# A change to a kernel

A Trainium2 kernel in raw Bass. Each change is traced through the code before it is run; then its result is given, and at the end why.

## The inputs

From the reference program:

~~~python
D_MODEL = 1024
BATCH = 1
SEQ = 512
DEPTH = 2
CHUNK = 64
LEFT_CHUNKS = 8
BAND = LEFT_CHUNKS + 1
N_HEADS = 16
HEAD_DIM = D_MODEL // N_HEADS
D_ATT = N_HEADS * HEAD_DIM
REL_CLIP = 128
N_REL = 2 * REL_CLIP + 1
D_RNN = ((4 * D_MODEL // 3 + 127) // 128) * 128
RNN_BLOCKS = 16
RNN_BLOCK_DIM = D_RNN // RNN_BLOCKS
CONV_WIDTH = 4
LRU_C = 8.0
D_FF = ((8 * D_MODEL // 3 + 127) // 128) * 128
EPS = 1e-6
IN_SPLITS = (D_RNN, 2 * D_RNN, 2 * D_RNN + D_ATT, 2 * D_RNN + 2 * D_ATT,
             2 * D_RNN + 3 * D_ATT, 2 * D_RNN + 3 * D_ATT + D_MODEL)
D_IN = 2 * D_RNN + 3 * D_ATT + 2 * D_MODEL
kernel_name = "hybrid_rglru_chunkattn_macaron"
_drawn_inputs = setup_inputs
def setup_inputs(seed: int = 0) -> dict:
    key = jax.random.key(seed)
    ks = jax.random.split(key, 32)
    nrm = lambda k, shape, scale: jax.random.normal(k, shape, jnp.float32) * scale
    gain = lambda k, shape: 1.0 + 0.02 * jax.random.normal(k, shape, jnp.float32)
    u = jax.random.uniform(ks[9], (DEPTH, D_RNN), jnp.float32, minval=0.9, maxval=0.999)
    a0 = u ** (1.0 / LRU_C)
    return {
        "x": nrm(ks[0], (BATCH, SEQ, D_MODEL), 1.0),
        "norm_ffn1": gain(ks[1], (DEPTH, D_MODEL)),
        "ffn1_w_gate": nrm(ks[2], (DEPTH, D_MODEL, D_FF), D_MODEL ** -0.5),
        "ffn1_w_up": nrm(ks[3], (DEPTH, D_MODEL, D_FF), D_MODEL ** -0.5),
        "ffn1_w_down": nrm(ks[4], (DEPTH, D_FF, D_MODEL), D_FF ** -0.5),
        "norm_mix": gain(ks[5], (DEPTH, D_MODEL)),
        "w_in": nrm(ks[6], (DEPTH, D_MODEL, D_IN), D_MODEL ** -0.5),
        "gate_bias": nrm(ks[7], (DEPTH, 2 * D_MODEL), 0.01),
        "conv_w": nrm(ks[8], (DEPTH, CONV_WIDTH, D_RNN), CONV_WIDTH ** -0.5),
        "conv_b": nrm(ks[10], (DEPTH, D_RNN), 0.01),
        "rg_w_a": nrm(ks[11], (DEPTH, RNN_BLOCKS, RNN_BLOCK_DIM, RNN_BLOCK_DIM), RNN_BLOCK_DIM ** -0.5),
        "rg_b_a": nrm(ks[12], (DEPTH, D_RNN), 0.01),
        "rg_w_x": nrm(ks[13], (DEPTH, RNN_BLOCKS, RNN_BLOCK_DIM, RNN_BLOCK_DIM), RNN_BLOCK_DIM ** -0.5),
        "rg_b_x": nrm(ks[14], (DEPTH, D_RNN), 0.01),
        "rg_lambda": jnp.log(a0) - jnp.log1p(-a0),
        "w_up_a": nrm(ks[15], (DEPTH, D_RNN, D_MODEL), D_RNN ** -0.5),
        "q_gain": gain(ks[16], (DEPTH, HEAD_DIM)),
        "k_gain": gain(ks[17], (DEPTH, HEAD_DIM)),
        "rel_table": nrm(ks[18], (DEPTH, N_HEADS, N_REL), 0.1),
        "w_up_b": nrm(ks[19], (DEPTH, D_ATT, D_MODEL), D_ATT ** -0.5),
        "w_out": nrm(ks[20], (DEPTH, D_MODEL, D_MODEL), D_MODEL ** -0.5),
        "norm_ffn2": gain(ks[21], (DEPTH, D_MODEL)),
        "ffn2_w_gate": nrm(ks[22], (DEPTH, D_MODEL, D_FF), D_MODEL ** -0.5),
        "ffn2_w_up": nrm(ks[23], (DEPTH, D_MODEL, D_FF), D_MODEL ** -0.5),
        "ffn2_w_down": nrm(ks[24], (DEPTH, D_FF, D_MODEL), D_FF ** -0.5),
    }
def setup_inputs(seed=0):
    import zlib
    import numpy as np
    out = dict(_drawn_inputs(seed))
    spreads = {}
    factors = {'norm_ffn1': 4.392,
     'norm_mix': 5.79,
     'gate_bias': 8.0,
     'rg_b_a': 23.293,
     'rg_b_x': 8.0,
     'q_gain': 8.0,
     'k_gain': 8.0,
     'rel_table': 7.362,
     'norm_ffn2': 4.984,
     'conv_b': 3.129}
    for name, (base, spread) in spreads.items():
        noise = np.random.default_rng([zlib.crc32(name.encode()), seed]).standard_normal(out[name].shape)
        drawn = base * np.exp(spread * noise) if base else spread * noise
        out[name] = __import__('jax').numpy.asarray(drawn.astype(out[name].dtype))
    for name, factor in factors.items():
        out[name] = (out[name] * factor).astype(out[name].dtype)
    return out
~~~

## The kernel

This version passes the check below. Parts that the changes do not touch are left out, as marked.

~~~python
from contextlib import ExitStack
import numpy as np
import concourse.bass as bass
from concourse import mybir
F32, F32R = mybir.dt.float32, mybir.dt.float32r
ACT, ALU = mybir.ActivationFunctionType, mybir.AluOpType
P = 128
D, S, DEPTH = 1024, 512, 2
HEADS, HD, CHUNK = 16, 64, 64
REL_CLIP, CONV, LRU_C, EPS = 128, 4, 8.0, 1e-6
RNN = ((4 * D // 3 + P - 1) // P) * P
RB = RNN // 16
FF = ((8 * D // 3 + P - 1) // P) * P
KD, KR, KF, KS = D // P, RNN // P, FF // P, S // P
PAIR = 2 * P
TURNS = FF // PAIR
SLOTS, AHEAD = 4, 3
CW = 4 * PAIR
XR0, YR0, Q0 = 0, RNN, 2 * RNN
K0, V0, G0 = Q0 + D, Q0 + 2 * D, Q0 + 3 * D
BANDS = [(m, g, k) for m in range(KR) for g in range(2) for k in (m - 1, m, m + 1) if 0 <= k < KR]
BPC = CW // P
RG_CHUNKS = -(-len(BANDS) // BPC)
G8 = [(0, 4), (4, 8)]
G22 = [(0, 4), (4, 8), (8, 12), (12, 16), (16, 20), (20, 22)]
G11A = [(0, 4), (4, 8), (8, 11)]
G11B = [(0, 3), (3, 6), (6, 9), (9, 11)]
UP_A = [G11A, G11A, G11B, G11B]
XR_CHUNKS = (KR // 2) * len(G8) + 1
FFN_CHUNKS = TURNS * 4 + (KD // 2) * len(G22)
MIX_CHUNKS = 2 * XR_CHUNKS + RG_CHUNKS + sum(map(len, UP_A)) + 2 * KD + 2 * KD + KD + KD + KD
CHUNKS = 2 * FFN_CHUNKS + MIX_CHUNKS
BEFORE_ATTENTION = FFN_CHUNKS + MIX_CHUNKS - 3 * KD
PAR, NPAR = {}, 0
# ... lines 35 to 38 left out
RELW = 2 * REL_CLIP + 1
RELPAD = 3 * P - 1
RELROW = 5 * P
SCRATCH = 2048
LINE = 512
SMALL_END = 200
TURNED = [(0, KS * P, (0,)), (KS * P, KS * P, (1, 3)), (2 * KS * P, 2 * P, (2,))]
LATE, EARLY = (3, 2), (1, 0)
BANDS_HELD = 3
HALF_LN2 = 0.5 * float(np.log(2.0))
TINY = 1e-37
PER_TURN = {"hi_made": 4, "lo_made": 4, "chunk_begun": 4, "for_dve": 4, "silu_made": 2, "to_split": 2,
            "split_hi": 2, "split_lo": 2,
            **{f"bank_read{b}": 1 for b in range(4)}, **{f"raw_loaded{s}": 16 for s in range(SLOTS)}}
PER_LAYER = {
    "hi_made": CHUNKS, "lo_made": CHUNKS, "chunk_begun": CHUNKS, "for_act": 57, "for_dve": 147,
    "silu_made": 4 * TURNS,
    "square_made": 3 * KD + 2 * KD, "square_used": 3 * KD + 2 * KD, "square_split": 2 * KD, "rstd_made": 3,
    "to_split": 3 * KD + 4 * TURNS + KR + KD, "split_hi": 106, "split_lo": 98,
    "conv_begun": KR, "gated": KR, "tanh_made": KR, "logs_made": KR, "diff_made": KR, "drive_made": KR,
    "conv_step": 2 * KR, "scan_step": 2 * KR, "soft_step": 18, "lam_exp": 1, "decay_made": 1,
    "gelu_made": KR, "qk_made": 2 * KD, "qk_rstd": 2 * KD, "band_masked": 1,
    "scored": HEADS * KS, "exp_made": HEADS * KS, "inv_made": HEADS, "late_prob": HEADS * 2, "early_prob": HEADS * 2,
    "turned0": KD * 3, "turned1": KD * 3, "heads_out": KD, "gb_made": KD, "gb_act": KD,
    "bank_read0": 47, "bank_read1": 46, "bank_read2": 55, "bank_read3": 55,
    "bank_read4": 48, "bank_read5": 46, "bank_read6": 27, "bank_read7": 27,
    **{f"raw_loaded{s}": 16 * CHUNKS // SLOTS for s in range(SLOTS)},
    **{f"band_loaded{n}": 32 * len(range(n, HEADS, BANDS_HELD)) for n in range(BANDS_HELD)}, "par_loaded": 16}
class Count:
    def __init__(self, start):
        self.n, self.loops = start, {}
    def value(self):
        v = self.n
        for reg, per in self.loops.values():
            v = reg * per + v
        return v
class Counts:
    def __init__(self, sems, starts):
        self.names = {id(s): n for n, s in sems.items()}
        self.all = {n: Count(starts.get(n, 0)) for n in sems}
        self.open = {}
    def step(self, sem, by=1):
        self.all[self.names[id(sem)]].n += by
    def made(self, sem, by=1):
        self.step(sem, by)
        return by
    def now(self, sem, back=0):
        self.step(sem, -back)
        v = self.all[self.names[id(sem)]].value()
        self.step(sem, back)
        return v
    def next(self, sem, by=1):
        self.step(sem, by)
        return self.now(sem)
    def enter(self, kind, table, reg, first=0):
        self.open[kind] = (table, first, {n: c.n for n, c in self.all.items()})
        for n, c in self.all.items():
            c.loops[kind] = (reg, table.get(n, 0))
            c.n -= first * table.get(n, 0)
    def leave(self, kind, passes):
        table, first, before = self.open.pop(kind)
        for n, c in self.all.items():
            per = table.get(n, 0)
            made = c.n + first * per - before[n]
            assert made in (0, per), (kind, n, made, per)
            c.n = before[n] + made * (passes - first)
            del c.loops[kind]
def trunk(nc, x_in, w_gate1, w_up1, w_down1, w_in, rg_band, w_up_a, w_up_b, w_out, w_gate2, w_up2, w_down2,
          params, rel_rev, first_gain, out):
    rel_rows = nc.dram_tensor("rel_rows", (DEPTH * HEADS, RELROW), F32)
    rel_band = nc.dram_tensor("rel_band", (DEPTH * HEADS, P, S), F32)
    ctx = ExitStack()
    with ctx:
        def sb(name, shape, dt=F32):
            return ctx.enter_context(nc.sbuf_tensor(name, shape, dt))
        def sem(name):
            return ctx.enter_context(nc.semaphore(name))
# ... lines 116 to 128 left out
        whi, wlo = sb("whi", [P, SLOTS, CW], F32R), sb("wlo", [P, SLOTS, CW], F32R)
# ... lines 130 to 133 left out
        def views(*parts):
            made = []
            with ExitStack() as scope:
                for n, (name, shape, dt) in enumerate(parts):
                    made.append(scope.enter_context(nc.sbuf_tensor(name, shape, dt)))
            return made
        R = KR * S
        act_hi, act_lo, gate, _ = views(("act_hi", [P, KF, S], F32R), ("act_lo", [P, KF, S], F32R),
                                        ("gate", [P, 2, S], F32), ("pad_f", [P, 2048 - 8], F32))
        u, u_hi, u_lo, r = views(("u", [P, KR, S], F32), ("u_hi", [P, KR, S], F32R), ("u_lo", [P, KR, S], F32R),
                                 ("r", [P, KR, S], F32))
        _, scan, y = views(("pad_a", [P, R], F32), ("scan", [P, KR, S], F32), ("y", [P, KR, S], F32))
        ya_hi, _, ya_lo = views(("ya_hi", [P, KR, S], F32R), ("pad_b", [P, 2 * R], F32), ("ya_lo", [P, KR, S], F32R))
        TRI, N = P * (KS * (KS + 1) // 2), KD * S
# ... lines 148 to 152 left out
        _, m_hi, m_lo = views(("pad_h", [P, 4 * N], F32), ("m_hi", [P, KD, S], F32R), ("m_lo", [P, KD, S], F32R))
# ... lines 154 to 159 left out
        bias_of = [tmp[:, 0, :], tmp[:, 1, :], band2[:, :]]
        ps = ctx.enter_context(nc.psum_tensor("ps", [P, 8, S], F32))
        hi_made, lo_made, chunk_begun = sem("hi_made"), sem("lo_made"), sem("chunk_begun")
        raw_loaded = [sem(f"raw_loaded{s}") for s in range(SLOTS)]
        for_act, for_dve = sem("for_act"), sem("for_dve")
        bank_read = [sem(f"bank_read{b}") for b in range(8)]
        silu_made = sem("silu_made")
        square_made, square_used, rstd_made = sem("square_made"), sem("square_used"), sem("rstd_made")
        square_split = sem("square_split")
        to_split, split_hi, split_lo = sem("to_split"), sem("split_hi"), sem("split_lo")
        conv_begun, conv_step, gated, tanh_made = sem("conv_begun"), sem("conv_step"), sem("gated"), sem("tanh_made")
        logs_made, diff_made, drive_made = sem("logs_made"), sem("diff_made"), sem("drive_made")
        scan_step, soft_step = sem("scan_step"), sem("soft_step")
        lam_exp, decay_made = sem("lam_exp"), sem("decay_made")
        gelu_made, qk_made, qk_rstd = sem("gelu_made"), sem("qk_made"), sem("qk_rstd")
        scored, exp_made, inv_made = sem("scored"), sem("exp_made"), sem("inv_made")
        late_prob, early_prob = sem("late_prob"), sem("early_prob")
        turned, heads_out = [sem(f"turned{e}") for e in range(2)], sem("heads_out")
        gb_made, gb_act = sem("gb_made"), sem("gb_act")
        band_masked = sem("band_masked")
        band_loaded = [sem(f"band_loaded{n}") for n in range(BANDS_HELD)]
        par_loaded = sem("par_loaded")
        counted = {
            "hi_made": hi_made, "lo_made": lo_made, "chunk_begun": chunk_begun, "for_act": for_act,
            "silu_made": silu_made, "for_dve": for_dve, "square_made": square_made, "square_used": square_used, "square_split": square_split,
            "rstd_made": rstd_made,
            "to_split": to_split, "split_hi": split_hi, "split_lo": split_lo, "conv_begun": conv_begun,
            "conv_step": conv_step, "gated": gated, "tanh_made": tanh_made, "logs_made": logs_made,
            "diff_made": diff_made, "drive_made": drive_made, "scan_step": scan_step, "soft_step": soft_step,
            "lam_exp": lam_exp, "decay_made": decay_made, "gelu_made": gelu_made, "qk_made": qk_made,
            "qk_rstd": qk_rstd, "scored": scored, "exp_made": exp_made, "inv_made": inv_made,
            "late_prob": late_prob, "early_prob": early_prob, "heads_out": heads_out,
            "gb_made": gb_made, "gb_act": gb_act,
            "band_masked": band_masked, "par_loaded": par_loaded,
# ... lines 194 to 202 left out
        STARTS = {"lo_made": SLOTS}
        def counts(**starts):
            return Counts(counted, {**STARTS, **starts})
        def mix_bank(n):
            return 2 + n % 6
        XR_T, RG_T, YR_T, G_T, UA_T, QK_T = np.cumsum([0, KR, 2 * KR, KR, KD, KD]).tolist()
        V_BANKS = [2, 3, 4, 5, 6, 7, 4, 5]
        UB_T, OUT_T = 0, KD
        def score_bank(e, i):
            return 2 * e + i % 2
        TURN_BANK, OUT_BANK, GB_BANK = (4, 5), 6, 7
        block = ctx.enter_context(nc.Block())
        @block.sync
        def _(sp):
            C = counts(lo_made=0)
            place = [0]
            def load(src, shape):
                s = place[0] % SLOTS
                place[0] += 1
                sp.wait_ge(lo_made, C.next(lo_made))
                n = int(np.prod(shape))
                dst = raw[:, s, 0:n].rearrange("p (a b) -> p a b", a=shape[0]) if len(shape) == 2 else raw[:, s, 0:n]
                sp.dma_start(dst, src).then_inc(raw_loaded[s], 16)
            def rows(w, kt):
                return w.rearrange("l (k p) n -> p (l k) n", p=P)
            def pairs(w, kt, l, col, n_pairs, groups):
                v_ = rows(w, kt)
                for j in range(n_pairs):
                    for a, b in (groups[j] if isinstance(groups[0], list) else groups):
                        load(v_[:, bass.ds(l * kt + a, b - a), col + j * PAIR:col + (j + 1) * PAIR], (b - a, PAIR))
            def ffn(w_gate, w_up, w_down, l):
                g_, u_ = rows(w_gate, KD), rows(w_up, KD)
                with sp.Fori(0, TURNS) as i:
                    C.enter("turn", PER_TURN, i)
                    for w in (g_, u_):
                        for a, b in G8:
                            load(w[:, bass.ds(l * KD + a, 4), bass.ds(i * PAIR, PAIR)], (4, PAIR))
                    C.leave("turn", TURNS)
                pairs(w_down, KF, l, 0, KD // 2, G22)
# ... lines 242 to 246 left out
            with sp.Fori(0, DEPTH) as l:
                C.enter("layer", PER_LAYER, l)
                sp.wait_ge(par_free, l + 1)
                sp.dma_start(par[:, :].rearrange("p (a n) -> p a n", a=1),
                             params.rearrange("l p n -> p l n")[:, bass.ds(l, 1), :]).then_inc(par_loaded, 16)
                ffn(w_gate1, w_up1, w_down1, l)
                win = rows(w_in, KD)
                for base, band in ((XR0, False), (0, True), (YR0, False)):
                    if band:
                        bands = rg_band.rearrange("l p n -> p l n")
                        for c in range(RG_CHUNKS):
                            n = min(CW, len(BANDS) * P - c * CW)
                            load(bands[:, bass.ds(l, 1), c * CW:c * CW + n], (1, n))
                    else:
                        pairs(w_in, KD, l, base, KR // 2, G8)
                        load(win[:, bass.ds(l * KD, KD), base + (KR - 1) * P:base + KR * P], (KD, P))
                pairs(w_in, KD, l, G0, KD // 2, G8)
                pairs(w_up_a, KR, l, 0, KD // 2, UP_A)
                pairs(w_in, KD, l, Q0, KD, G8)
                sp.wait_ge(band_masked, C.next(band_masked))
                sp.wait_ge(rel_stored, 32)
                def band_of(head):
                    n = head % BANDS_HELD
                    rows_ = rel_band[:, :, :].rearrange("h p n -> p h n")[:, bass.ds(l * HEADS + head, 1), :]
                    for p_, w_ in ((0, S - CHUNK), (CHUNK, S)):
                        sp.dma_start(bias_of[n][p_:p_ + CHUNK, 0:w_].rearrange("p (a n) -> p a n", a=1),
                                     rows_[p_:p_ + CHUNK, :, 0:w_]).then_inc(band_loaded[n], 16)
# ... lines 274 to 299 left out
            for t in range(KS):
                for half in range(2):
                    sp.wait_ge(out_made[half], t + 1)
                    at = slice(half * S, (half + 1) * S)
                    sp.dma_start(out_t[:, t, at], y_tok[:, t, at]).then_inc(out_stored, 16)
            sp.wait_ge(out_stored, 2 * KS * 16)
        @block.gpsimd
        def _(pool):
            C = counts()
            nc.gpsimd.memset(soft[:, 0, :], 0.0).then_inc(chunk_begun, AHEAD)
            nc.gpsimd.memset(soft[:, 1, :], 0.0).then_inc(square_used, 2)
            nc.gpsimd.memset(soft[:, 2, :], 0.0).then_inc(par_free, 1)
            nc.gpsimd.memset(ident[:, :], 0.0).then_inc(consts_made, 1)
# ... lines 313 to 321 left out
            def lo(c, s):
                pool.wait_ge(hi_made, c + 1)
                nc.gpsimd.tensor_tensor(wlo[:, s, :], raw[:, s, :], whi[:, s, :].bitcast(F32), ALU.subtract
                                        ).then_inc(lo_made, 1)
# ... lines 326 to 332 left out
                def ring(c):
                    lo(l * CHUNKS + BEFORE_ATTENTION + c, (BEFORE_ATTENTION + c) % SLOTS)
# ... lines 335 to 345 left out
        def _(act):
            C = counts()
            place = [0]
            def ring(n=1):
                for _ in range(n):
                    s = place[0] % SLOTS
                    place[0] += 1
                    act.wait_ge(chunk_begun, C.next(chunk_begun))
                    act.wait_ge(raw_loaded[s], C.next(raw_loaded[s], 16))
                    nc.scalar.activation(whi[:, s, :], raw[:, s, :], ACT.Copy).then_inc(hi_made, C.made(hi_made))
            def col(name, j=0):
                return par[:, PAR[name] + j:PAR[name] + j + 1]
            def read(b, dst, func, **how):
                act.wait_ge(for_act, C.next(for_act))
                nc.scalar.activation(dst, ps[:, b, :], func, **how).then_inc(bank_read[b], C.made(bank_read[b]))
            def hi_of(dst, src):
                act.wait_ge(to_split, C.next(to_split))
                nc.scalar.activation(dst, src, ACT.Copy).then_inc(split_hi, C.made(split_hi))
            def squared(t, src):
                act.wait_ge(square_used, C.next(square_used))
                nc.scalar.activation(square[:, t % 2, :], src, ACT.Square).then_inc(square_made, C.made(square_made))
            def summed(ahead):
                C.step(square_used, ahead)
                act.wait_ge(square_used, C.now(square_used))
                C.step(square_used, -ahead)
            def rstd_from(b):
                act.preload_act_table_set("natural_log_exp_and_others")
                summed(2)
                nc.scalar.activation(rstd, ps[:, b, :], ACT.Ln, scale=1.0 / D, bias=EPS
                                     ).then_inc(bank_read[b], C.made(bank_read[b]))
                act.wait_ge(bank_read[b], C.now(bank_read[b]))
                nc.scalar.activation(rstd, rstd, ACT.Exp, scale=-0.5).then_inc(rstd_made, C.made(rstd_made))
            def renewed(t, b, to_ffn):
                C.step(bank_read[b])
                if to_ffn:
                    hi_of(h_hi[:, t, :], tmp[:, t % 2, :])
                else:
                    act.wait_ge(bank_read[b], C.now(bank_read[b]))
                if to_ffn or t < KD - 2:
                    squared(t, x[:, t, :])
                else:
                    C.step(square_used)
                    nc.scalar.activation(tmp[:, t % 2, :], x[:, t, :], ACT.Square
                                         ).then_inc(square_made, C.made(square_made))
            def ffn(to_ffn):
                with act.Fori(0, TURNS) as i:
                    C.enter("turn", PER_TURN, i)
                    ring(2)
                    for m in range(2):
                        C.step(bank_read[m])
                        act.wait_ge(bank_read[m], C.now(bank_read[m]))
                        nc.scalar.activation(gate[:, m, :], gate[:, m, :], ACT.Silu
                                             ).then_inc(silu_made, C.made(silu_made))
                    ring(2)
                    for m in range(2):
# ... lines 401 to 408 left out
            for t in range(KD + 1):
                if t < KD:
                    act.wait_ge(for_act, C.next(for_act))
                    nc.scalar.activation(x[:, t, :], ps[:, t, :], ACT.Copy
                                         ).then_inc(bank_read[t], C.made(bank_read[t]))
# ... lines 414 to 424 left out
            with act.Fori(0, DEPTH) as l:
# ... lines 426 to 437 left out
                def conv_init(t):
                    act.wait_ge(for_act, C.next(for_act))
                    nc.scalar.activation(u[:, t, :], ps[:, mix_bank(XR_T + t), :], ACT.Identity,
                                         scale=col("conv_w", (CONV - 1) * KR + t), bias=col("conv_b", t)
                                         ).then_inc(conv_begun, C.made(conv_begun))
                    C.step(bank_read[mix_bank(XR_T + t)])
                def conv_hi(t):
                    act.wait_ge(bank_read[mix_bank(XR_T + t)], C.now(bank_read[mix_bank(XR_T + t)]))
                    nc.scalar.activation(u_hi[:, t, :], u[:, t, :], ACT.Copy).then_inc(split_hi, C.made(split_hi))
                for t in range(0, KR, 2):
                    ring()
                    if t:
                        conv_hi(t - 2)
                        conv_hi(t - 1)
                    if t + 1 < KR:
                        ring()
                        conv_init(t)
                        conv_init(t + 1)
                conv_init(KR - 1)
                conv_hi(KR - 1)
                blocks = chunks = 0
                for m in range(KR):
                    for g in range(2):
                        blocks += sum(b[:2] == (m, g) for b in BANDS)
                        while chunks * BPC < blocks:
                            ring()
                            chunks += 1
                        if g and m >= 2:
                            act.wait_ge(gated, C.next(gated))
                        read(mix_bank(RG_T + 2 * m + g), gate[:, m % 2, :] if g else r[:, m, :], ACT.Sigmoid,
                             bias=col("b_x" if g else "b_a", m))
                act.wait_ge(bank_read[mix_bank(RG_T + 2 * KR - 1)], C.now(bank_read[mix_bank(RG_T + 2 * KR - 1)]))
                act.wait_ge(decay_made, C.next(decay_made))
                for m in range(KR):
# ... lines 472 to 512 left out
                def head_rstd(t, ahead):
                    if t >= 2:
                        act.wait_ge(qk_made, C.next(qk_made))
                    summed(ahead)
                    nc.scalar.activation(gate[:, t % 2, :], ps[:, t % 2, :], ACT.Ln, scale=1.0 / HD, bias=EPS
                                         ).then_inc(bank_read[t % 2], C.made(bank_read[t % 2]))
                    act.wait_ge(bank_read[t % 2], C.now(bank_read[t % 2]))
                    nc.scalar.activation(gate[:, t % 2, :], gate[:, t % 2, :], ACT.Exp, scale=-0.5
                                         ).then_inc(qk_rstd, C.made(qk_rstd))
                for t in range(0, 2 * KD, 2):
                    ring(2)
                    for n in (t, t + 1):
                        b = mix_bank(QK_T + n)
                        act.wait_ge(for_act, C.next(for_act))
                        C.step(square_used)
                        act.wait_ge(square_used, C.now(square_used))
                        nc.scalar.activation(square[:, n % 2, :], ps[:, b, :], ACT.Square)
                        nc.scalar.activation(square_hi[:, n % 2, :], ps[:, b, :], ACT.Square
                                             ).then_inc(square_made, C.made(square_made))
                        nc.scalar.activation(qk[n // KD][:, n % KD, :], ps[:, b, :], ACT.Copy
                                             ).then_inc(bank_read[b], C.made(bank_read[b]))
# ... lines 534 to 540 left out
                for b in V_BANKS:
                    C.step(bank_read[b])
                def exps(blocks):
                    for i in blocks:
                        for e in range(2):
                            b = score_bank(e, i)
                            C.step(bank_read[b])
                            act.wait_ge(bank_read[b], C.now(bank_read[b]))
                            part = prob[e][:, tri(i):tri(i + 1)]
                            nc.scalar.activation(part, part, ACT.Exp, scale=-1.0, bias=mx[:, e, i:i + 1],
                                                 accum_out=total[:, e, i:i + 1]).then_inc(exp_made, C.made(exp_made))
# ... lines 552 to 593 left out
        def _(dve):
            C = counts(square_used=2)
            def col(name, j=0):
                return par[:, PAR[name] + j:PAR[name] + j + 1]
            def lo_of(dst, src, hi):
                dve.wait_ge(split_hi, C.next(split_hi))
                nc.vector.tensor_tensor(dst, src, hi.bitcast(F32), ALU.subtract).then_inc(split_lo, C.made(split_lo))
            def added(t):
                dve.wait_ge(square_made, C.next(square_made, 2 if t == 1 else 1))
                if t > 1:
                    dve.wait_ge(square_used, C.now(square_used))
                nc.vector.tensor_tensor(square[:, t % 2, :], square[:, t % 2, :], square[:, (t + 1) % 2, :], ALU.add
                                        ).then_inc(square_used, C.made(square_used))
            def squares_behind(t):
                if 2 <= t < KD - 1:
                    added(t - 1)
                if t == KD - 1:
                    C.step(square_made, 2)
                    C.step(square_used, 3)
# ... lines 613 to 628 left out
                def scaled(t):
                    nc.vector.scalar_tensor_tensor(tmp[:, t % 2, :], x[:, t, :], col(name, t), rstd, ALU.mult,
                                                   ALU.mult).then_inc(to_split, C.made(to_split))
# ... lines 632 to 678 left out
            with dve.Fori(0, DEPTH) as l:
# ... lines 680 to 717 left out
                def conv(t):
                    b = mix_bank(XR_T + t)
                    dve.wait_ge(conv_begun, C.next(conv_begun))
                    for back in range(1, CONV):
                        ins = nc.vector.scalar_tensor_tensor(
                            u[:, t, back:S], ps[:, b, 0:S - back], col("conv_w", (CONV - 1 - back) * KR + t),
                            u[:, t, back:S], ALU.mult, ALU.add)
                        if back < CONV - 1:
                            ins.then_inc(conv_step, C.made(conv_step))
                            dve.wait_ge(conv_step, C.now(conv_step))
                        else:
                            ins.then_inc(bank_read[b], C.made(bank_read[b]))
# ... lines 730 to 741 left out
                def yr_out(t):
                    dve.wait_ge(for_dve, C.next(for_dve))
                    nc.vector.tensor_copy(y[:, t, :], ps[:, mix_bank(YR_T + t), :]
                                      ).then_inc(bank_read[mix_bank(YR_T + t)], C.made(bank_read[mix_bank(YR_T + t)]))
# ... lines 746 to 762 left out
                def gated_h(t):
                    dve.wait_ge(gelu_made, C.next(gelu_made))
                    nc.vector.tensor_tensor(tmp[:, t % 2, :], y[:, t, :], scan[:, t, :], ALU.mult
                                            ).then_inc(to_split, C.made(to_split))
# ... lines 767 to 794 left out
                def square_rest(t):
                    dve.wait_ge(square_made, C.next(square_made))
                    nc.vector.tensor_tensor(square_lo[:, t % 2, :], square[:, t % 2, :],
                                            square_hi[:, t % 2, :].bitcast(F32), ALU.subtract
                                            ).then_inc(square_split, C.made(square_split))
                def qk_scaled(t):
                    C.step(bank_read[t % 2])
                    dve.wait_ge(qk_rstd, C.next(qk_rstd))
                    part = qk[t // KD][:, t % KD, :]
                    nc.vector.scalar_tensor_tensor(part, part, col("k_gain") if t >= KD else qg[:, :],
                                                   gate[:, t % 2, :], ALU.mult, ALU.mult
                                                   ).then_inc(qk_made, C.made(qk_made))
# ... lines 807 to 828 left out
                def inverted(blocks):
                    at = slice(min(blocks), max(blocks) + 1)
                    dve.wait_ge(exp_made, C.next(exp_made, 2 * len(blocks)))
                    nc.vector.reciprocal(inv[:, :, at], total[:, :, at]).then_inc(inv_made, C.made(inv_made))
                def normalised(blocks, ready):
                    dve.wait_ge(inv_made, C.now(inv_made))
                    for i in blocks:
                        for e in range(2):
                            part = prob[e][:, tri(i):tri(i + 1)]
                            nc.vector.tensor_scalar(part, part, inv[:, e, i:i + 1], None, ALU.mult
                                                    ).then_inc(ready, C.made(ready))
                def v_out(half):
                    for t in range(KS):
                        b = V_BANKS[half * KS + t]
                        dve.wait_ge(for_dve, C.next(for_dve))
                        nc.vector.tensor_copy(v[:, t, half * S:(half + 1) * S], ps[:, b, :]
                                              ).then_inc(bank_read[b], C.made(bank_read[b]))
# ... lines 846 to 871 left out
                def merged(t):
                    b = mix_bank(UB_T + t)
                    dve.wait_ge(for_dve, C.next(for_dve))
                    dve.wait_ge(gb_act, C.next(gb_act))
                    nc.vector.tensor_tensor(tmp[:, t % 2, :], ps[:, b, :], gb_out[:, t, :], ALU.mult
                                            ).then_inc(bank_read[b], C.made(bank_read[b]))
                    dve.wait_ge(bank_read[b], C.now(bank_read[b]))
                    nc.vector.tensor_tensor(tmp[:, t % 2, :], tmp[:, t % 2, :], ya_out[:, t, :], ALU.add
                                            ).then_inc(to_split, C.made(to_split))
# ... lines 881 to 894 left out
                C.step(bank_read[4])
                dve.wait_ge(rstd_made, C.next(rstd_made))
                nc.vector.tensor_copy(next_gain[:, :], par[:, PAR["ffn1_next"]:PAR["ffn1_next"] + KD]
                                      ).then_inc(par_free, 1)
                ffn(True)
                C.leave("layer", DEPTH)
            for t in range(KS):
                dve.wait_ge(for_dve, C.next(for_dve))
                nc.vector.tensor_copy(y_tok[:, t, S:D], ps[:, 2 * t + 1, :]).then_inc(out_made[1], 1)
        @block.tensor
        def _(pe):
            C = counts(square_used=2)
            place = [0]
            begun = [True]
            def chunk():
                s = place[0] % SLOTS
                place[0] += 1
                pe.wait_ge(lo_made, C.next(lo_made))
                begun[0] = False
                return s
            def product(b, w_hi, w_lo, x_hi, x_lo, start, stop):
                ins = pe.matmul(ps[:, b, :], w_hi, x_lo, start=start, stop=False)
                if not begun[0]:
                    ins.then_inc(chunk_begun, C.made(chunk_begun))
                    begun[0] = True
                pe.matmul(ps[:, b, :], w_hi, x_hi, start=False, stop=False)
                return pe.matmul(ps[:, b, :], w_lo, x_hi, start=False, stop=stop)
            def columns(s, at, m):
                return whi[:, s, at + m * P:at + (m + 1) * P], wlo[:, s, at + m * P:at + (m + 1) * P]
            def pair(groups, kt, banks, hi, lo, ready, wait, behind=None):
                for g, (a, z) in enumerate(groups):
                    s = chunk()
                    for m, b in enumerate(banks):
                        if g == 0:
                            pe.wait_ge(bank_read[b], C.now(bank_read[b]))
                        for kk in range(a, z):
                            if wait and m == 0:
                                pe.wait_ge(split_lo, C.next(split_lo))
                            ins = product(b, *columns(s, (kk - a) * PAIR, m), hi[:, kk, :], lo[:, kk, :],
                                          kk == 0, kk == kt - 1)
                        if g == len(groups) - 1:
                            ins.then_inc(ready, C.made(ready))
                            C.step(bank_read[b])
                    if behind:
                        behind(g)
            def single(b, hi, lo, ready):
                s = chunk()
                pe.wait_ge(bank_read[b], C.now(bank_read[b]))
                for kk in range(KD):
                    ins = product(b, *columns(s, kk * P, 0), hi[:, kk, :], lo[:, kk, :], kk == 0, kk == KD - 1)
                ins.then_inc(ready, C.made(ready))
                C.step(bank_read[b])
            def summed(b, parts):
                last = len(parts) - 1
                C.step(square_made, KD - last)
                pe.wait_ge(square_used, C.next(square_used, KD - last - 1))
                pe.wait_ge(bank_read[b], C.now(bank_read[b]))
                for n, part in enumerate(parts):
                    if n:
                        pe.wait_ge(square_made, C.next(square_made))
                    pe.matmul(ps[:, b, :], ones[:, :], part, start=n == 0, stop=n == last
                              ).then_inc(square_used, C.made(square_used))
                C.step(bank_read[b])
            def ffn():
                pair(G8, KD, (0, 1), h_hi, h_lo, for_dve, True,
                     lambda g: g == 0 and summed(4, [square[:, 0, :], square[:, 1, :]]))
                pair(G8, KD, (2, 3), h_hi, h_lo, for_dve, False)
                with pe.Fori(1, TURNS) as i:
                    C.enter("turn", PER_TURN, i, 1)
                    pair(G8, KD, (0, 1), h_hi, h_lo, for_dve, False)
                    pair(G8, KD, (2, 3), h_hi, h_lo, for_dve, False)
                    C.leave("turn", TURNS)
                for j in range(KD // 2):
                    pair(G22, KF, (4 + 2 * (j % 2), 5 + 2 * (j % 2)), act_hi, act_lo, for_dve, j == 0)
            pe.wait_ge(consts_made, 5)
            for n in range(KS):
                pe.wait_ge(x_loaded[n], 16)
                for t in range(KD):
                    ins = pe.transpose(ps[:, t, n * P:(n + 1) * P], x_tok[:, n, t * P:(t + 1) * P], ident[:, :])
                    if n == KS - 1:
                        ins.then_inc(for_act, C.made(for_act))
                        C.step(bank_read[t])
            with pe.Fori(0, DEPTH) as l:
                C.enter("layer", PER_LAYER, l)
                ffn()
                summed(0, [square[:, 1, :], tmp[:, 0, :], tmp[:, 1, :]])
                for t in range(0, KR - 1, 2):
                    pair(G8, KD, (mix_bank(XR_T + t), mix_bank(XR_T + t + 1)), h_hi, h_lo, for_act, t == 0)
                single(mix_bank(XR_T + KR - 1), h_hi, h_lo, for_act)
                seen = 0
                for n, (m, g, kk) in enumerate(BANDS):
                    if n % BPC == 0:
                        s = chunk()
                    while seen <= kk:
                        pe.wait_ge(split_lo, C.next(split_lo))
                        seen += 1
                    b = mix_bank(RG_T + 2 * m + g)
                    first = n == 0 or BANDS[n - 1][:2] != (m, g)
                    last = n + 1 == len(BANDS) or BANDS[n + 1][:2] != (m, g)
                    if first:
                        pe.wait_ge(bank_read[b], C.now(bank_read[b]))
                    ins = product(b, *columns(s, n % BPC * P, 0), u_hi[:, kk, :], u_lo[:, kk, :], first, last)
                    if last:
                        ins.then_inc(for_act, C.made(for_act))
                        C.step(bank_read[b])
                for t in range(0, KR - 1, 2):
                    pair(G8, KD, (mix_bank(YR_T + t), mix_bank(YR_T + t + 1)), h_hi, h_lo, for_dve, False)
                single(mix_bank(YR_T + KR - 1), h_hi, h_lo, for_dve)
                for t in range(0, KD, 2):
                    pair(G8, KD, (mix_bank(G_T + t), mix_bank(G_T + t + 1)), h_hi, h_lo, for_act, False)
                for t in range(0, KD, 2):
                    pair(UP_A[t // 2], KR, (mix_bank(UA_T + t), mix_bank(UA_T + t + 1)), ya_hi, ya_lo, for_dve,
                         t == 0)
                def head_sums(t):
                    for n in (t, t + 1):
                        C.step(square_made)
                        pe.wait_ge(square_split, C.next(square_split))
                        pe.wait_ge(bank_read[n % 2], C.now(bank_read[n % 2]))
                        pe.matmul(ps[:, n % 2, :], ones_head[:, :], square_lo[:, n % 2, :], start=True, stop=False)
                        pe.matmul(ps[:, n % 2, :], ones_head[:, :], square_hi[:, n % 2, :], start=False, stop=True
                                  ).then_inc(square_used, C.made(square_used))
                        C.step(bank_read[n % 2])
                for t in range(0, 2 * KD, 2):
                    pair(G8, KD, (mix_bank(QK_T + t), mix_bank(QK_T + t + 1)), h_hi, h_lo, for_act, False)
                    if t:
                        head_sums(t - 2)
                def scores(t, blocks):
                    for i in blocks:
                        for e in range(2):
                            b = score_bank(e, i)
                            pe.wait_ge(bank_read[b], C.now(bank_read[b]))
                    for i in blocks:
                        for e in range(2):
                            head = slice(e * HD, (e + 1) * HD)
                            pe.matmul(ps[:, score_bank(e, i), 0:(i + 1) * P], q[head, t, i * P:(i + 1) * P],
                                      k[head, t, 0:(i + 1) * P], start=True, stop=True
                                      ).then_inc(scored, C.made(scored))
                            C.step(bank_read[score_bank(e, i)])
                for half in range(2):
                    for a in range(0, KD, 2):
                        s = chunk()
                        for t in range(KS):
# ... lines 1037 to 1039 left out
                            for kk in (a, a + 1):
# ... lines 1041 to 1044 left out
                                if not begun[0]:
                                    ins.then_inc(chunk_begun, C.made(chunk_begun))
                                    begun[0] = True
                                pe.matmul(ps[:, b, :], h_hi[:, kk, tok], w, start=False, stop=False)
                                ins = pe.matmul(ps[:, b, :], h_hi[:, kk, tok], wlo[:, s, at:at + S], start=False,
                                                stop=kk == KD - 1)
                            if a == KD - 2:
                                ins.then_inc(for_dve, C.made(for_dve))
                                C.step(bank_read[b])
                        if (half, a) == (0, 0):
# ... lines 1055 to 1062 left out
                def gate_b(kks):
                    for kk in kks:
                        ins = product(GB_BANK, *columns(gb_slot, kk * P, 0), h_hi[:, kk, :], h_lo[:, kk, :],
                                      kk == 0, kk == KD - 1)
                    if kk == KD - 1:
                        ins.then_inc(gb_made, C.made(gb_made))
                        C.step(bank_read[GB_BANK])
                def turn(g):
                    _, _, keys = TURNED[g]
                    for e in range(2):
                        pe.wait_ge(bank_read[TURN_BANK[e]], C.now(bank_read[TURN_BANK[e]]))
                        at = 0
                        for j in keys:
                            for i in range(j, KS):
                                ins = pe.transpose(ps[:, TURN_BANK[e], at:at + P],
                                                   prob[e][:, tri(i) + j * P:tri(i) + (j + 1) * P], ident[:, :])
                                at += P
                        ins.then_inc(turned[e], C.made(turned[e]))
                        C.step(bank_read[TURN_BANK[e]])
                def weighted(t):
                    for b in (*TURN_BANK, OUT_BANK):
                        pe.wait_ge(bank_read[b], C.now(bank_read[b]))
                    for g, (_, _, keys) in enumerate(TURNED):
                        at = 0
                        for j in keys:
# ... lines 1088 to 1092 left out
                            at += (KS - j) * P
                    ins.then_inc(heads_out, C.made(heads_out))
                    C.step(bank_read[OUT_BANK])
                for t in range(KD):
                    gb_slot = chunk()
                    pe.wait_ge(bank_read[GB_BANK], C.now(bank_read[GB_BANK]))
                    pe.wait_ge(late_prob, C.next(late_prob, 2 * len(LATE)))
                    pe.wait_ge(early_prob, C.next(early_prob, 2 * len(EARLY)))
                    turn(0)
                    gate_b([0])
# ... lines 1103 to 1120 left out
                for m in range(2):
                    b = mix_bank(UB_T + m)
                    for kk in range(*G8[1]):
                        ins = product(b, *columns(s, (kk - G8[1][0]) * PAIR, m), o_hi[:, kk, :], o_lo[:, kk, :],
                                      False, kk == KD - 1)
                    ins.then_inc(for_dve, C.made(for_dve))
                    C.step(bank_read[b])
                for t in range(2, KD, 2):
# ... lines 1129 to 1135 left out
            for t in range(KS):
                for half in range(2):
                    for n in range(KD // 2):
                        ins = pe.transpose(ps[:, 2 * t + half, n * P:(n + 1) * P],
                                           x[:, half * (KD // 2) + n, t * P:(t + 1) * P], ident[:, :])
                    ins.then_inc(for_dve if half else for_act, C.made(for_dve if half else for_act))
def tri(i):
    return P * (i * (i + 1) // 2)
def kernel(**inputs):
    import concourse.bacc as bacc
    from concourse.bass_utils import run_bass_kernel_spmd as run
    a = {n: np.ascontiguousarray(v) for n, v in inputs.items()}
    def tiles(v):
        return v.reshape(DEPTH, -1, P).transpose(0, 2, 1)
    conv = a["conv_w"].reshape(DEPTH, CONV * RNN)
    params = np.concatenate(
        [tiles(v) for v in (np.roll(a["norm_ffn1"], -1, axis=0), a["norm_mix"], a["norm_ffn2"], a["gate_bias"])]
        + [tiles(conv)]
        + [tiles(a[n]) for n in ("conv_b", "rg_b_a", "rg_b_x", "rg_lambda")]
        + [np.concatenate([a[n], a[n]], axis=1)[:, :, None] for n in ("q_gain", "k_gain")], axis=2)
    band = np.zeros((DEPTH, P, len(BANDS) * P), np.float32)
    for n, (m, g, kk) in enumerate(BANDS):
        for blk in range(RNN // RB):
            r0, r1 = max(blk * RB, kk * P), min((blk + 1) * RB, (kk + 1) * P)
            c0, c1 = max(blk * RB, m * P), min((blk + 1) * RB, (m + 1) * P)
            if r0 < r1 and c0 < c1:
                w = a["rg_w_x" if g else "rg_w_a"]
                band[:, r0 - kk * P:r1 - kk * P, n * P + c0 - m * P:n * P + c1 - m * P] = \
                    w[:, blk, r0 - blk * RB:r1 - blk * RB, c0 - blk * RB:c1 - blk * RB]
    rel = a["rel_table"][:, :, ::-1].reshape(DEPTH * HEADS, RELW)
    arrays = {
# ... lines 1167 to 1173 left out
    args = [nc.dram_tensor(n, v.shape, mybir.dt.from_np(v.dtype), kind="ExternalInput").ap()
            for n, v in arrays.items()]
    args.append(nc.dram_tensor("out", (1, S, D), F32, kind="ExternalOutput").ap())
# ... lines 1177 to 1179 left out
~~~

## The check

Each version is built for the chip and then run in the instruction-level simulator with its race detector on. The run must end, and the outputs must be finite and agree with the reference within bounds. A version can fail by a data race, a semaphore race, a deadlock, NaN or inf, wrong values, a read of memory that it has not written, or a refusal by the build. The simulator fills memory that was never written with NaN and refuses most reads of bytes that still belong to an earlier tile.

## Change 1, to the kernel above

~~~diff
--- before.py
+++ after.py
@@ -18,9 +18,22 @@
 CW = 4 * PAIR
 XR0, YR0, Q0 = 0, RNN, 2 * RNN
 K0, V0, G0 = Q0 + D, Q0 + 2 * D, Q0 + 3 * D
-BANDS = [(m, g, k) for m in range(KR) for g in range(2) for k in (m - 1, m, m + 1) if 0 <= k < KR]
-BPC = CW // P
-RG_CHUNKS = -(-len(BANDS) // BPC)
+HALF = P // 2
+def rg_blocks():
+    blocks = []
+    for m in range(KR):
+        below, above = m * P % RB, -(m + 1) * P % RB
+        if 0 < below <= HALF and 0 < above <= HALF:
+            blocks += [(m, [(0, m, 0, P)]), (m, [(0, m - 1, HALF, P), (1, m + 1, 0, HALF)]),
+                       (m, [(1, m, 0, P)]), (m, [(0, m + 1, 0, HALF), (1, m - 1, HALF, P)])]
+        else:
+            blocks += [(m, [(g, k, 0, P)]) for g in range(2) for k in (m - 1, m, m + 1) if 0 <= k < KR]
+    return blocks
+BLOCKS = rg_blocks()
+BPC = CW // P - 1
+RG_CHUNKS = -(-len(BLOCKS) // BPC)
+def rg_at(m, g):
+    return [n for n, (of, parts) in enumerate(BLOCKS) if of == m and any(p[0] == g for p in parts)]
 G8 = [(0, 4), (4, 8)]
 G22 = [(0, 4), (4, 8), (8, 12), (12, 16), (16, 20), (20, 22)]
 G11A = [(0, 4), (4, 8), (8, 11)]
@@ -255,8 +268,8 @@
                     if band:
                         bands = rg_band.rearrange("l p n -> p l n")
                         for c in range(RG_CHUNKS):
-                            n = min(CW, len(BANDS) * P - c * CW)
-                            load(bands[:, bass.ds(l, 1), c * CW:c * CW + n], (1, n))
+                            n = min(BPC, len(BLOCKS) - c * BPC) * P
+                            load(bands[:, bass.ds(l, 1), c * BPC * P:c * BPC * P + n], (1, n))
                     else:
                         pairs(w_in, KD, l, base, KR // 2, G8)
                         load(win[:, bass.ds(l * KD, KD), base + (KR - 1) * P:base + KR * P], (KD, P))
@@ -455,11 +468,10 @@
                         conv_init(t + 1)
                 conv_init(KR - 1)
                 conv_hi(KR - 1)
-                blocks = chunks = 0
+                chunks = 0
                 for m in range(KR):
                     for g in range(2):
-                        blocks += sum(b[:2] == (m, g) for b in BANDS)
-                        while chunks * BPC < blocks:
+                        while chunks * BPC <= rg_at(m, g)[-1]:
                             ring()
                             chunks += 1
                         if g and m >= 2:
@@ -982,21 +994,29 @@
                     pair(G8, KD, (mix_bank(XR_T + t), mix_bank(XR_T + t + 1)), h_hi, h_lo, for_act, t == 0)
                 single(mix_bank(XR_T + KR - 1), h_hi, h_lo, for_act)
                 seen = 0
-                for n, (m, g, kk) in enumerate(BANDS):
+                for n, (m, parts) in enumerate(BLOCKS):
                     if n % BPC == 0:
                         s = chunk()
-                    while seen <= kk:
+                    while seen <= max(kk for _, kk, _, _ in parts):
                         pe.wait_ge(split_lo, C.next(split_lo))
                         seen += 1
-                    b = mix_bank(RG_T + 2 * m + g)
-                    first = n == 0 or BANDS[n - 1][:2] != (m, g)
-                    last = n + 1 == len(BANDS) or BANDS[n + 1][:2] != (m, g)
-                    if first:
-                        pe.wait_ge(bank_read[b], C.now(bank_read[b]))
-                    ins = product(b, *columns(s, n % BPC * P, 0), u_hi[:, kk, :], u_lo[:, kk, :], first, last)
-                    if last:
-                        ins.then_inc(for_act, C.made(for_act))
-                        C.step(bank_read[b])
+                    for g, _, _, _ in parts:
+                        b = mix_bank(RG_T + 2 * m + g)
+                        if n == rg_at(m, g)[0]:
+                            pe.wait_ge(bank_read[b], C.now(bank_read[b]))
+                    at = slice(n % BPC * P, (n % BPC + 1) * P)
+                    for i, (w, u_) in enumerate(((whi, u_lo), (whi, u_hi), (wlo, u_hi))):
+                        for g, kk, r0, r1 in parts:
+                            b = mix_bank(RG_T + 2 * m + g)
+                            done = i == 2 and n == rg_at(m, g)[-1]
+                            ins = pe.matmul(ps[:, b, :], w[r0:r1, s, at], u_[r0:r1, kk, :],
+                                            start=i == 0 and n == rg_at(m, g)[0], stop=done)
+                            if not begun[0]:
+                                ins.then_inc(chunk_begun, C.made(chunk_begun))
+                                begun[0] = True
+                            if done:
+                                ins.then_inc(for_act, C.made(for_act))
+                                C.step(bank_read[b])
                 for t in range(0, KR - 1, 2):
                     pair(G8, KD, (mix_bank(YR_T + t), mix_bank(YR_T + t + 1)), h_hi, h_lo, for_dve, False)
                 single(mix_bank(YR_T + KR - 1), h_hi, h_lo, for_dve)
@@ -1153,8 +1173,8 @@
         + [tiles(conv)]
         + [tiles(a[n]) for n in ("conv_b", "rg_b_a", "rg_b_x", "rg_lambda")]
         + [np.concatenate([a[n], a[n]], axis=1)[:, :, None] for n in ("q_gain", "k_gain")], axis=2)
-    band = np.zeros((DEPTH, P, len(BANDS) * P), np.float32)
-    for n, (m, g, kk) in enumerate(BANDS):
+    band = np.zeros((DEPTH, P, len(BLOCKS) * P), np.float32)
+    for n, (m, g, kk) in [(n, (m, g, kk)) for n, (m, parts) in enumerate(BLOCKS) for g, kk, _, _ in parts]:
         for blk in range(RNN // RB):
             r0, r1 = max(blk * RB, kk * P), min((blk + 1) * RB, (kk + 1) * P)
             c0, c1 = max(blk * RB, m * P), min((blk + 1) * RB, (m + 1) * P)
~~~

### Trace

1. The diff, in order.
   - Constants: `BANDS` gives way to `BLOCKS` from `rg_blocks()`. `BPC` becomes `CW // P - 1`. `RG_CHUNKS` is recomputed and `rg_at` added.
   - Sync: the band load takes 7 blocks per chunk into `raw[:, s, 0:n]` (`lo_made`, `raw_loaded`).
   - Scalar: the `ring()` count before each gate read follows `rg_at(m, g)[-1]`.
   - Tensor: the RG loop issues matmuls directly, some on partition halves. It touches `whi`, `wlo`, `u_hi`, `u_lo`, banks `mix_bank(RG_T + 2m + g)`, `split_lo`, `bank_read`, `chunk_begun` and `for_act`.
   - Host: `band` has `len(BLOCKS) * P` columns, filled per part.

2. Sizes. RNN = 1408, RB = 88, KR = 11, CW = 1024. The pairs (below, above) for m = 0..10 are (0,48), (40,8), (80,56), (32,16), (72,64), (24,24), (64,72), (16,32), (56,80), (8,40), (48,0). In `-(m + 1) * P % RB` the minus binds first and Python's remainder is non-negative, so m=1 gives -256 % 88 = 8. Both values lie in 1..64 only for m = 1, 3, 5, 7, 9. Block counts are 4,4,6,4,6,4,6,4,6,4,4, total 52. `BPC` = 7, and ceil(52/7) = 8. The old count was ceil(62/8) = 8. `CHUNKS`, `BEFORE_ATTENTION`, the slot phases and `PER_LAYER` therefore all hold.

3. Does halving drop nonzero weights? A diagonal block starting before column m·128 starts `below` rows earlier, so in tile m-1 its rows are 128-below..127. With below at most 64 these lie in 64..127. In tile m+1 they are 0..above-1, inside 0..63. For m=1, tile 0 rows 88..127 and tile 2 rows 0..7 are used. The shared blocks take `(0, m - 1, HALF, P)` with `(1, m + 1, 0, HALF)` and then the reverse, so each gate gets m, m-1 and m+1 exactly once.

4. Does the host overwrite one part with the other? The comprehension yields (n, (m, g, kk)) for each part, and the write covers rows `r0 - kk * P:r1 - kk * P`. For m=1's first shared block these are rows 88..127 from `rg_w_a` and rows 0..7 from `rg_w_x`. They are disjoint, and the rest is zero. A single-part block keeps the old full layout.

5. Loads. Chunk 0 carries columns 0..895, chunk 3 carries 2688..3583, and chunk 7 has min(7, 3) = 3 blocks, columns 6272..6655, ending at the array's 6656. The scalar and pool engines still process all 1024 columns of the slot, so columns 896..1023 need an earlier writer. The last XR load `(KD, P)` and the preceding `(4, PAIR)` loads each write 1024 columns; each slot was filled in the FFN or XR phase. Those columns are finite leftovers, and PE reads at most (6+1)·128 = 896. No unwritten byte is consumed.

6. Scalar rings. For (0,0) the last block is 1, so one ring. For (1,0) the list is blocks 4, 5, 7, so the last is 7 and a second ring comes first. For m=5 the last of both gates is 27 and chunks stand at 4 (3·7 = 21 ≤ 27 < 28). For m=10 gate 1 the last is 51, and 7·7 = 49 ≤ 51 gives the eighth. Total eight, equal to the loads and to PE's `chunk()` calls at n = 0, 7, 14, 21, 28, 35, 42, 49.

7. Can the longer open time of two gate banks deadlock? At m=1, g0 opens `mix_bank(13)` = 3 and g1 opens `mix_bank(14)` = 4 one block later; both close at block 7. A bank's former RG user is gate m-3, or an XR tile for the first three m. A gate's reader on the scalar engine comes earlier than any ring for m, an XR tile's last reader is the vector engine's `conv`, behind `conv_begun`, and both need only earlier work. A ring for chunk c needs `chunk_begun` at c+1 with 3 given in advance, so PE must have begun chunk c-3. Chunk 1 of RG is awaited while PE consumes chunk 0. No cycle appears. The `gated` wait for m ≥ 2 depends on gate m-2, already read.

8. `for_act` order. In a paired m both gates end in the last block at i == 2, with parts ordered g0 then g1. The scalar reads go (m,0) then (m,1). In the other m, g0's blocks precede g1's. There are 22 increments as before, and each bank gets one `C.step`. The Trainium skill says matmuls complete in program order, so each count implies its whole accumulation group.

9. `split_lo` waits. `seen` rises to max(kk)+1: 2 after m=0, 3 at block 5 of m=1, and 11 at m=9's first shared block (kk = 10). Eleven waits, as the table needs. All conv work on the scalar queue precedes the gates, so the slightly earlier wait blocks nothing.

10. Accumulation flags. g0 starts in the m block at i=0. g1 starts in the first shared block, i=0, with rows 0:64. Output covers all 128 partitions and 512 columns in either case, so `start` covers the full bank whatever the contraction length. Banks 2 + n % 6 differ for neighbouring n, so opening g1 does not clear g0. The terms remain hi·lo, hi·hi, lo·hi.

11. Do different row tiles collide in one bank? The Trainium skill warns that row tiles run concurrently and may not write one bank together. At m=1, block 5 alternates rows 64:128 into bank 3 with rows 0:64 into bank 4. Block 6 uses all 128 rows into bank 4. Block 7 alternates rows 0:64 into bank 3 with rows 64:128 into bank 4. Between a bank's two opposite halves lies full-array block 6, which occupies both row groups. Neighbouring half-row matmuls always target different banks.

12. Operand legality. `w[r0:r1, s, at]` and `u_[r0:r1, kk, :]` start at the same partition, 0 or 64, with 64 rows; outputs start at 0. `scores` already issues 64-row contractions at both starts, though its operand dtype is not printed. Here both operands are F32R, and the skill states no length restriction for it.

13. Slot reuse and overlays. The first matmul of each chunk carries `chunk_begun`; chunk 5 begins at n=35 with rows 64:128 after full-row block 34, and in-order completion covers the prior slot readers. `scan` overlays `u_hi` and `y` overlays `u_lo`. `yr_out` follows YR products issued after RG. The scalar logs follow the wait on the last RG bank's read; the scan lines are partly left out, but the last `for_act` still follows every RG matmul.

14. Names. `HALF`, `BLOCKS` and `rg_at` precede use, and no printed `BANDS` use remains. The left-out lines cannot be checked for one.

15. Weighing. No fault was found. The riskiest access is the pair of half-row matmul streams sharing gate banks; the full-row block `(m, [(1, m, 0, P)])` between the shared ones closes it. The forecast is a pass, with residual doubt on F32R half-row operands.

Verdict before the run: it passes the check (chance of passing: 86 in 100).

### Result

The version failed with a data race.

~~~text
PsumBankConflict: PSUM bank conflict (core 0): PE WRITE(ps) and the earlier PE WRITE(ps) both use PSUM bank 3, partitions 0-31, and nothing orders them: the earlier instruction is PE instruction #1905 and engine PE is only synchronized with PE instructions through #1849. PSUM collision: two Tensor Engine matmuls from different row tiles (stationary operands at SBUF partitions 64 and 0, tiling mode 64x128) write the same PSUM bank quadrant (partitions 0-127 and 0-127) without ordering. The PE array runs different row tiles of one tiling mode concurrently; on trn2 this is NRT error 1004 (PSUM_COLLISION) at 4 or more fp32 columns per matmul and silently wrong sums at 1-2 columns.
Prior Instruction I-7590 :  PE Matmult out=[dt.float32@ps_set+1536:[[4096, 128], [1, 512]]] in=[dt.float32r@u_hi_set+360448:[[5632, 64], [1, 512]], dt.float32r@wlo_set+265856:[[4096, 64], [1, 128]]] start_tensor_calc=False stop_tensor_calc=False tile_size=(64, 128) tile_position=(64, 0) 
Current Instruction I-7598 :  PE Matmult wait:S[lo_made]>=R[PE_tmp_7595] out=[dt.float32@ps_set+1536:[[4096, 128], [1, 512]]] in=[dt.float32r@u_lo_set+1024:[[5632, 64], [1, 512]], dt.float32r@whi_set:[[4096, 64], [1, 128]]] start_tensor_calc=False stop_tensor_calc=False tile_size=(64, 128) tile_position=(0, 0)  update:S[chunk_begun]++1
~~~

## Trying a fix

Both writes go to `ps` element 1536, bank 3. The prior one reads `wlo` at 265856 = 64·4096 + 3712, slot 3 column 640, and `u_hi` tile 0: block 5, rows 64:128. The current one reads `whi` at 0 and `u_lo` at 1024, tile 2: block 7, rows 0:64. Step 11 relied on block 6, but that block writes bank 4 and raises nothing the tensor engine waits on. `w[r0:r1, s, at]` created the two row tiles. Bank 4 has the same slip with the halves exchanged, and m = 3, 5, 7, 9 repeat both. Each second shared block must wait until the first one's matmuls have completed. The rows follow from where `u` lies, so reordering cannot remove the pair; a counted semaphore before the second block orders both banks and keeps the packing.

~~~diff
--- before.py
+++ after.py
@@ -74,4 +74,5 @@
     "scored": HEADS * KS, "exp_made": HEADS * KS, "inv_made": HEADS, "late_prob": HEADS * 2, "early_prob": HEADS * 2,
     "turned0": KD * 3, "turned1": KD * 3, "heads_out": KD, "gb_made": KD, "gb_act": KD,
+    "half_made": sum(len(parts) == 2 for _, parts in BLOCKS),
     "bank_read0": 47, "bank_read1": 46, "bank_read2": 55, "bank_read3": 55,
     "bank_read4": 48, "bank_read5": 46, "bank_read6": 27, "bank_read7": 27,
@@ -191,4 +192,5 @@
         gb_made, gb_act = sem("gb_made"), sem("gb_act")
         band_masked = sem("band_masked")
+        half_made = sem("half_made")
         band_loaded = [sem(f"band_loaded{n}") for n in range(BANDS_HELD)]
         par_loaded = sem("par_loaded")
@@ -204,5 +206,5 @@
             "late_prob": late_prob, "early_prob": early_prob, "heads_out": heads_out,
             "gb_made": gb_made, "gb_act": gb_act,
-            "band_masked": band_masked, "par_loaded": par_loaded,
+            "band_masked": band_masked, "par_loaded": par_loaded, "half_made": half_made,
             **{f"turned{e}": turned[e] for e in range(2)},
             **{f"bank_read{b}": bank_read[b] for b in range(8)},
@@ -1005,4 +1007,8 @@
                         if n == rg_at(m, g)[0]:
                             pe.wait_ge(bank_read[b], C.now(bank_read[b]))
+                    shared = len(parts) == 2
+                    closing = n == rg_at(m, 0)[-1]
+                    if shared and closing:
+                        pe.wait_ge(half_made, C.now(half_made))
                     at = slice(n % BPC * P, (n % BPC + 1) * P)
                     for i, (w, u_) in enumerate(((whi, u_lo), (whi, u_hi), (wlo, u_hi))):
@@ -1018,4 +1024,6 @@
                                 ins.then_inc(for_act, C.made(for_act))
                                 C.step(bank_read[b])
+                            if shared and not closing and i == 2:
+                                ins.then_inc(half_made, C.made(half_made))
                 for t in range(0, KR - 1, 2):
                     pair(G8, KD, (mix_bank(YR_T + t), mix_bank(YR_T + t + 1)), h_hi, h_lo, for_dve, False)
~~~

The last matmul of each half in the first shared block raises `half_made`, and the second shared block waits for both, so banks 3 and 4 and their later counterparts are ordered. Five pairs make 10 increments per layer, equal to the 10 shared blocks in `PER_LAYER`. The wait needs only earlier tensor work, so it adds no cycle. What remains is the left-out lines' handling of one more semaphore, or a value or ordering fault that the first one hid. Chance of passing: 88 in 100.

The patched version passed the check.

The run confirms that waiting for the first shared block's completion satisfies the check, and it raises no second fault; the patched version was not run on a chip. The patch cures the fault: `half_made` adds a real completion wait. It gives up letting a second shared block start before the first one's last matmuls finish, and keeps the packing. The printed lines show no further place to mend.

## Why change 1 failed

The rule stands in the message and on the Trainium skill's PSUM page: different row tiles may not access one bank at the same time, and software must synchronize them. The check does not take a full-row matmul into another bank as such a synchronization. Before the change every matmul of this loop took all 128 rows through `columns`, so no bank's group held two row tiles.

The message predicts error 1004 on a chip, and the skill measured it for overlapping row tiles. The skill also says that matmuls complete in program order, and four 512-column matmuls intervene: block 5's last gate 1 term and the three of block 6. Whether the two writes would overlap on silicon was not run, and is unclear.

The trace in hindsight. Step 11 went wrong. It found the blocks and banks, then closed on "Between a bank's two opposite halves lies full-array block 6, which occupies both row groups." That took an occupied array for an ordering.

The printed loop shows the gap: between blocks 5 and 7 the tensor engine waits only on `lo_made` through `chunk()`, since `seen` is already 3 from block 5 and `bank_read` is waited on only at `n == rg_at(m, g)[0]`. That `lo_made` wait does not follow block 5's completion. Step 12 compared the operands with `scores`, but `score_bank` keeps each head half on its own banks, so no bank there alternates row tiles without a reader's wait.

Step 15 repeated the same closure. Step 6 also placed the eighth ring wrongly: gate 0 of m=10 ends at block 49, and 7·7 = 49 ≤ 49 already gives it there, not at gate 1. Its total of eight rings holds, as do the numbers in steps 2 and 9.

To carry over. When a matmul accumulation is split into partition halves, list for each PSUM bank and quadrant the row tile of every write, in the same group or not, and require that an explicit drain of the tensor engine, or a semaphore wait which follows the earlier write's completion, directly or through another engine, comes before a different row tile of that tiling mode writes there. Program order or a full-row matmul into another bank does not satisfy the checker.
